# A change to a kernel

A Trainium2 kernel in Tile. Each change is traced through the code before it is run; then its result is given, and at the end why.

## The inputs

From the reference program:

~~~python
D_MODEL = 1024
BATCH = 1
SEQ = 1024
DEPTH = 1
A_HEAD_DIM = 64
A_WIDTH = D_MODEL // 2
A_HEADS = A_WIDTH // A_HEAD_DIM
CHUNK = 128
B_HEAD_DIM = 64
B_WIDTH = D_MODEL // 2
B_HEADS = B_WIDTH // B_HEAD_DIM
DILATED_PATTERNS = ((128, 1), (512, 4), (2048, 16))
BAND_BLOCK = 128
MIX_WIDTH = A_WIDTH + B_WIDTH
IN_COLS = 2 * A_WIDTH + 3 * B_WIDTH
N_EXPERTS = 32
TOP_K = 4
D_EXPERT = D_MODEL
SWIGLU_ALPHA = 1.702
SWIGLU_LIMIT = 7.0
MOE_BLOCK = 128
DN_ALPHA = (2 * DEPTH) ** 0.25
DN_BETA = (8 * DEPTH) ** -0.25
LN_EPS = 1e-5
kernel_name = "hybrid_sgu_dilated_attn_moe_deepnorm"
_first_inputs = setup_inputs
_narrow_inputs = setup_inputs
_drawn_inputs = setup_inputs
def setup_inputs(seed: int = 0) -> dict:
    key = jax.random.key(seed)
    ks = jax.random.split(key, 24)
    n = lambda i, shape: jax.random.normal(ks[i], shape, jnp.float32)
    L, D, E, F = DEPTH, D_MODEL, N_EXPERTS, D_EXPERT
    return {
        "x": n(0, (BATCH, SEQ, D)),
        "w_in": n(1, (L, D, IN_COLS)) * D ** -0.5,
        "sgu_w": n(2, (L, A_HEADS, CHUNK, CHUNK)) * CHUNK ** -0.5,
        "sgu_b": 1.0 + 0.02 * n(3, (L, A_HEADS, CHUNK)),
        "sgu_ln_g": 1.0 + 0.02 * n(4, (L, A_WIDTH)),
        "sgu_ln_b": 0.02 * n(5, (L, A_WIDTH)),
        "mix_norm_g": 1.0 + 0.02 * n(6, (L, MIX_WIDTH)),
        "w_out": n(7, (L, MIX_WIDTH, D)) * MIX_WIDTH ** -0.5 * DN_BETA,
        "ln1_g": 1.0 + 0.02 * n(8, (L, D)),
        "ln1_b": 0.02 * n(9, (L, D)),
        "w_router": n(10, (L, D, E)) * D ** -0.5,
        "b_router": 0.01 * n(11, (L, E)),
        "w_gate": n(12, (L, E, D, F)) * D ** -0.5,
        "b_gate": 0.01 * n(13, (L, E, F)),
        "w_up": n(14, (L, E, D, F)) * D ** -0.5,
        "b_up": 0.01 * n(15, (L, E, F)),
        "w_down": n(16, (L, E, F, D)) * F ** -0.5 * DN_BETA,
        "b_down": 0.01 * n(17, (L, E, D)),
        "ln2_g": 1.0 + 0.02 * n(18, (L, D)),
        "ln2_b": 0.02 * n(19, (L, D)),
    }
def setup_inputs(seed=0):
    import zlib
    import numpy as np
    out = dict(_first_inputs(seed))
    spreads = {}
    factors = {'sgu_b': 16.334,
     'sgu_ln_g': 24.293,
     'sgu_ln_b': 19.028,
     'mix_norm_g': 2.782,
     'b_router': 3.549,
     'b_gate': 22.644,
     'b_up': 33.251,
     'b_down': 8.0,
     'ln2_g': 8.482,
     'ln2_b': 8.272}
    for name, (base, spread) in spreads.items():
        noise = np.random.default_rng([zlib.crc32(name.encode()), seed]).standard_normal(out[name].shape)
        drawn = base * np.exp(spread * noise) if base else spread * noise
        out[name] = __import__('jax').numpy.asarray(drawn.astype(out[name].dtype))
    for name, factor in factors.items():
        out[name] = (out[name] * factor).astype(out[name].dtype)
    return out
def setup_inputs(seed=0):
    out = dict(_narrow_inputs(seed))
    wider = {'sgu_b': 3.96, 'sgu_ln_g': 3.68, 'sgu_ln_b': 4.17, 'ln2_g': 3.28, 'ln2_b': 3.28}
    for name, times in wider.items():
        mean = out[name].mean()
        out[name] = (mean + times * (out[name] - mean)).astype(out[name].dtype)
    return out
def setup_inputs(seed=0):
    import zlib
    import numpy as np
    out = dict(_drawn_inputs(seed))
    spreads = {}
    factors = {}
    for name, (base, spread) in spreads.items():
        noise = np.random.default_rng([zlib.crc32(name.encode()), seed]).standard_normal(out[name].shape)
        drawn = base * np.exp(spread * noise) if base else spread * noise
        out[name] = __import__('jax').numpy.asarray(drawn.astype(out[name].dtype))
    for name, factor in factors.items():
        out[name] = (out[name] * factor).astype(out[name].dtype)
    return out
~~~

## The kernel

This version passes the check below. Parts that the changes do not touch are left out, as marked.

~~~python
import math
from contextlib import ExitStack
import numpy as np
import concourse.bass as bass
import concourse.tile as tile
from concourse import mybir
from concourse.bass import ds
FT = mybir.dt.float32
FR = mybir.dt.float32r
BF = mybir.dt.bfloat16
I32 = mybir.dt.int32
U32 = mybir.dt.uint32
AF = mybir.ActivationFunctionType
OP = mybir.AluOpType
AX = mybir.AxisListType
PSUM = bass.MemoryType.PSUM
DRAM = bass.MemoryType.DRAM
T = 1024
D = 1024
P = 128
KT = D // P
NT = T // P
HEADS = 8
E = 32
TOPK = 4
SLOTS = 1152
DUMMY = 128
ALPHA = 2.0 ** 0.25
EPS = 1e-5
SWIGLU_ALPHA = 1.702
LIMIT = 7.0
GELU_C = math.sqrt(2.0 / math.pi)
# ... lines 33 to 40 stand in the diff
    j = np.arange(T)[None, :]
    d = (7 - j // P) * P + p - j % P
    mult = ((d <= 128).astype(np.float64) + ((d % 4 == 0) & (d <= 512)) + (d % 16 == 0)) * (d >= 0)
    tab = np.where(mult > 0, -np.log(np.maximum(mult, 1.0)), BIG)
    f = np.arange(P)[None, :]
    e64 = np.arange(64)[:, None]
    e32 = np.arange(E)[None, :]
    return {
        "c_tab": tab.astype(np.float32),
        "c_ident": (p == f).astype(np.float32),
        "c_le": (p <= f).astype(np.float32),
        "c_lt": (p < f).astype(np.float32),
        "c_dup": (e64 % E == e32).astype(np.float32),
        "c_ecol": np.arange(E, dtype=np.float32)[:, None],
        "c_caps": np.array(CAPS, np.float32)[:, None],
    }
def layer(tc, i, out, dbg=None):
    nc = tc.nc
    V, S, G, TE, SP = nc.vector, nc.scalar, nc.gpsimd, nc.tensor, nc.sync
    top = ExitStack()
    cp = top.enter_context(tc.tile_pool(name="consts", bufs=1))
    dp = top.enter_context(tc.tile_pool(name="scratch", bufs=1, space=DRAM))
    ab = dp.tile([8, P, T], FT, name="ab")
    hs = dp.tile([T + DUMMY, D], FT, name="hs")
    ys = dp.tile([T + DUMMY, D], FT, name="ys")
    table = dp.tile([E * SLOTS, 2], I32, name="table")
    def const(name, shape, src, dt=FT):
        t = cp.tile(shape, dt, name=name)
        G.dma_start(out=t, in_=src)
        return t
    ident = const("ident", [P, P], i["c_ident"])
# ... lines 72 to 74 left out
    perm = cp.tile([64, E], FT, name="perm")
    order = cp.tile([1, E], I32, name="order")
    ovf = cp.tile([1, 2 * MAXOV + 1], I32, name="ovf")
    def rsqrt(pool, v, n, tag):
        y = pool.tile([P, n], FT, name=tag + "_y", bufs=2)
        w = pool.tile([P, n], FT, name=tag + "_w", bufs=2)
        V.tensor_scalar(y.bitcast(I32), v.bitcast(I32), 1, None, op0=OP.arith_shift_right)
        V.tensor_scalar(y.bitcast(I32), y.bitcast(I32), -1, MAGIC, op0=OP.mult, op1=OP.add)
        for _ in range(3):
            V.tensor_tensor(w, y, y, op=OP.mult)
            V.scalar_tensor_tensor(w, w, -0.5, v, op0=OP.mult, op1=OP.mult)
            V.scalar_tensor_tensor(y, w, 1.5, y, op0=OP.add, op1=OP.mult)
        return y
    def split(hi, lo, src):
        S.activation(hi, src, AF.Copy)
        V.tensor_tensor(lo, src, hi.bitcast(FT), op=OP.subtract)
    def mm3(o, ah, al, bh, bl, start, stop):
        TE.matmul(o, ah, bh, start=start, stop=False)
        TE.matmul(o, ah, bl, start=False, stop=False)
        TE.matmul(o, al, bh, start=False, stop=stop)
# ... lines 95 to 97 left out
    with tc.tile_pool(name="a", bufs=1) as A, tc.tile_pool(name="ap", bufs=1, space=PSUM) as AP:
        xh, xl = [], []
        raw_of = {}
        def load_seg(g, s):
            off = {"q": 0, "k": 1024, "va": 2048, "vg": 3072, "u": 4096}[s]
            r = A.tile([P, KT, P], FT, name="raw", bufs=3)
            SP.dma_start(out=r, in_=i["w_in"][g][:, off:off + 1024])
            return r
        def load_w(g, s):
            r = load_seg(g, s)
            h = A.tile([P, KT, P], FR, name="wh", bufs=2)
            l = A.tile([P, KT, P], FR, name="wl", bufs=2)
            split(h, l, r)
            return h, l
        def load_v(g):
            h = A.tile([P, KT, 2, P], FR, name="vh")
            l = A.tile([P, KT, 2, P], FR, name="vl")
            for n, s in enumerate(("va", "vg")):
                r = load_seg(g, s)
                split(h[:, :, n, :], l[:, :, n, :], r)
            return h, l
        def load_x(k):
            r = A.tile([P, T], FT, name="raw", bufs=3)
# ... lines 121 to 130 left out
        G.dma_start(out=tab, in_=i["c_tab"])
        ws = A.tile([P, HEADS, P], FT, name="ws")
        G.dma_start(out=ws, in_=i["sgu_wT"])
        le = A.tile([P, P], FT, name="le")
        G.dma_start(out=le, in_=i["c_le"])
        V.tensor_tensor(ws, ws, le.unsqueeze(1).to_broadcast([P, HEADS, P]), op=OP.mult)
        lng = A.tile([P, 512], FT, name="lng")
        G.dma_start(out=lng, in_=i["sgu_ln_g"].to_broadcast([P, 512]))
        lnb = A.tile([P, 512], FT, name="lnb")
        G.dma_start(out=lnb, in_=i["sgu_ln_b"].to_broadcast([P, 512]))
# ... lines 141 to 193 left out
        def sgu(g, w):
            vn = vn_of.pop(g)
            at = A.tile([P, T], FT, name="t4", bufs=3)
            for half in range(2):
                u = A.tile([P, 512], FT, name="u2", bufs=2)
                gelu2(u, proj_T(w, half), [P, 512])
                ps = AP.tile([P, 4, P], FT, name="mm", bufs=2)
                for n in range(4):
                    for h in range(2):
                        TE.matmul(ps[h * 64:h * 64 + 64, n], vn[:, half * 4 + n, h * 64:h * 64 + 64],
                                  ws[:, g * 2 + h, :], start=True, stop=True)
                t = A.tile([P, 512], FT, name="t2", bufs=3)
                V.tensor_tensor(t.rearrange("p (n c) -> p n c", c=P), ps,
                                bs[:, g:g + 1, :].to_broadcast([P, 4, P]), op=OP.add)
                V.scalar_tensor_tensor(at[:, half * 512:half * 512 + 512], u, 0.5, t, op0=OP.mult, op1=OP.mult)
            add_sq(0, g, at)
        q_of, k_of = {}, {}
        def queries(g, w):
            qh = [A.tile([P, T], FR, name=f"qh{h}") for h in range(2)]
            ql = A.tile([P, T], FR, name="ql")
            for half in range(2):
                ps = proj_T(w, half)
                s = slice(half * 512, half * 512 + 512)
                for h in range(2):
                    c = slice(h * 64, h * 64 + 64)
                    for o in range(2):
                        S.activation(qh[h][o * 64:o * 64 + 64, s], ps[c], AF.Copy, scale=-0.125)
                    V.scalar_tensor_tensor(ql[c, s], ps[c], -0.125, qh[h][c, s].bitcast(FT),
                                           op0=OP.mult, op1=OP.subtract)
            q_of[g] = qh, ql
        def keys(g, w):
            ks = [A.tile([P, T], FR, name=f"ks{h}") for h in range(2)]
            for half in range(2):
                ps = proj_T(w, half)
                s = slice(half * 512, half * 512 + 512)
                for h in range(2):
                    c = slice(h * 64, h * 64 + 64)
                    o = slice(64 - h * 64, 128 - h * 64)
                    S.activation(ks[h][c, s], ps[c], AF.Copy)
                    V.tensor_tensor(ks[h][o, s], ps[c], ks[h][c, s].bitcast(FT), op=OP.subtract)
            k_of[g] = ks
        def attend(g):
            (qh, ql), ks, va = q_of[g], k_of[g], va_of[g]
            bt = A.tile([P, T], FT, name="t4", bufs=3)
            for qt in range(NT):
                n = (qt + 1) * P
                pts = []
                for h in range(2):
                    c = slice(h * 64, h * 64 + 64)
                    t = slice(qt * P, qt * P + P)
                    ps = AP.tile([P, T], FT, name="s", bufs=2)
                    for b in range(0, n, 512):
                        e = min(max(n, b + 256), b + 512)
                        TE.matmul(ps[:, b:e], qh[h][:, t], ks[h][:, b:e], start=True, stop=False)
                        TE.matmul(ps[:, b:e], ql[c, t], ks[h][c, b:e], start=False, stop=True)
                    pr = A.tile([P, T], FT, name="pr", bufs=2)
                    m = A.tile([P, 3], FT, name="m", bufs=4)
                    V.tensor_tensor_reduce(pr[:, :n], ps[:, :n], tab[:, T - n:], scale=1.0, scalar=3.0e38,
                                           op0=OP.add, op1=OP.min, accum_out=m[:, 0:1])
                    S.activation(pr[:, :n], pr[:, :n], AF.Exp, bias=m[:, 0:1], scale=-1.0, accum_out=m[:, 1:2])
                    V.reciprocal(m[:, 2:3], m[:, 1:2])
                    V.tensor_scalar(pr[:, :n], pr[:, :n], m[:, 2:3], None, op0=OP.mult)
                    pt = A.tile([P, T], FT, name="pt", bufs=3)
                    for b in range(0, n, 512):
                        e = min(n, b + 512)
                        tp = AP.tile([P, 512], FT, name="tp", bufs=1)
                        for o in range(b, e, P):
                            TE.transpose(tp[:, o - b:o - b + P], pr[:, o:o + P], ident)
                        S.activation(pt[:, b:e], tp[:, :e - b], AF.Copy)
                    pts.append(pt)
                po = AP.tile([P, P], FT, name="po", bufs=1)
                for kt in range(qt + 1):
                    for h in range(2):
                        TE.matmul(po[h * 64:h * 64 + 64], va[:, kt, h * 64:h * 64 + 64],
# ... lines 268 to 270 left out
        values(0, wv0)
        queries(0, load_w(0, "q"))
        keys(0, load_w(0, "k"))
        for g in range(1, 4):
            sgu(g - 1, load_w(g - 1, "u"))
            values(g, load_v(g))
            attend(g - 1)
            queries(g, load_w(g, "q"))
            keys(g, load_w(g, "k"))
# ... lines 280 to 291 stand in the diff
        SP.dma_start(out=table.rearrange("(p s) c -> p (s c)", p=96), in_=fill.rearrange("p s c -> p (s c)"))
        tok = B.tile([P, NT], I32, name="tok")
        G.iota(tok, pattern=[[P, NT]], base=0, channel_multiplier=1)
        ie_i = B.tile([P, E], I32, name="iei")
        G.iota(ie_i, pattern=[[1, E]], base=0, channel_multiplier=0)
        ie = B.tile([P, E], FT, name="ie")
        V.tensor_copy(ie, ie_i)
        lt = B.tile([P, P], FT, name="lt")
        G.dma_start(out=lt, in_=i["c_lt"])
        ltb = B.tile([P, P], BF, name="ltb")
        V.tensor_copy(ltb, lt)
        oneb = B.tile([P, P], BF, name="oneb")
        V.memset(oneb, 1.0)
        ones = B.tile([P, 2], FT, name="ones")
        V.memset(ones, 1.0)
        mg = B.tile([P, 8], FT, name="mg")
        G.dma_start(out=mg, in_=i["mix_g"])
        rows = {}
        for n, w in (("ln1_g", D), ("ln1_b", D), ("b_router", E)):
            rows[n] = B.tile([P, w], FT, name="r" + n)
# ... lines 312 to 317 stand in the diff
            SP.dma_start(out=r, in_=ab[k])
            w = B.tile([P, D], FT, name="wor", bufs=2)
            SP.dma_start(out=w, in_=i["w_out"][:, k, :])
            h = B.tile([P, T], FR, name=f"mh{k}")
            l = B.tile([P, T], FR, name=f"ml{k}")
            S.activation(h, r, AF.Copy, scale=mg[:, k:k + 1])
            V.scalar_tensor_tensor(l, r, mg[:, k:k + 1], h.bitcast(FT), op0=OP.mult, op1=OP.subtract)
            mh.append(h)
            ml.append(l)
            h = B.tile([P, D], FR, name=f"oh{k}")
            l = B.tile([P, D], FR, name=f"ol{k}")
            split(h, l, w)
            oh.append(h)
            ol.append(l)
        pss = BP.tile([P, 16, 2], FT, name="b", bufs=8)
        for x in range(2):
            for t in range(NT):
                TE.matmul(pss[:, x * NT + t, :], sq[x][:, t * P:t * P + P], ones, start=True, stop=True)
        ms = B.tile([P, 16], FT, name="ms")
        V.tensor_scalar(ms, pss[:, :, 0], 1.0 / 512, EPS, op0=OP.mult, op1=OP.add)
        rr = rsqrt(B, ms, 16, "rr")
        def mix(t):
            ps = [BP.tile([P, 512], FT, name="b", bufs=8) for _ in range(4)]
            c = slice(t * P, t * P + P)
            for x in range(2):
                for k in range(4):
                    for half in range(2):
                        d = slice(half * 512, half * 512 + 512)
                        mm3(ps[x * 2 + half], mh[x * 4 + k][:, c], ml[x * 4 + k][:, c],
                            oh[x * 4 + k][:, d], ol[x * 4 + k][:, d], k == 0, k == 3)
            return ps
        sels = []
        def norm_route(t, ps):
            xr = B.tile([P, D], FT, name="xr", bufs=2)
            SP.dma_start(out=xr, in_=i["x"][t * P:t * P + P])
            h = B.tile([P, D], FT, name="h", bufs=2)
            S.activation(xr, xr, AF.Copy, scale=ALPHA)
            st = B.tile([P, 2, 6], FT, name="st", bufs=2)
            for half in range(2):
                d = slice(half * 512, half * 512 + 512)
                V.scalar_tensor_tensor(xr[:, d], ps[half], rr[:, t:t + 1], xr[:, d], op0=OP.mult, op1=OP.add)
                V.scalar_tensor_tensor(xr[:, d], ps[2 + half], rr[:, NT + t:NT + t + 1], xr[:, d],
                                       op0=OP.mult, op1=OP.add)
                V.bn_stats(st[:, half], xr[:, d])
            mv = B.tile([P, 2], FT, name="mv", bufs=2)
            V.bn_aggr(mv, st)
            V.tensor_scalar(mv[:, 1:2], mv[:, 1:2], EPS, None, op0=OP.add)
            rs = rsqrt(B, mv[:, 1:2], 1, "rl")
            V.tensor_scalar(xr, xr, mv[:, 0:1], rs, op0=OP.subtract, op1=OP.mult)
# ... lines 367 to 375 stand in the diff
                for n in range(4):
                    k = q * 4 + n
                    TE.transpose(tp[:, n], h[:, k * P:k * P + P], ident)
                S.activation(hT[:, q * 4:q * 4 + 4], tp, AF.Copy)
            pl = BP.tile([P, P], FT, name="b", bufs=8)
            for k in range(KT):
                TE.matmul(pl[:E], wr[:, k, :], hT[:, k, :], start=k == 0, stop=k == KT - 1)
            lT = B.tile([E, P], FT, name="lT", bufs=2)
            V.tensor_copy(lT, pl[:E])
            pt = BP.tile([P, E], FT, name="b", bufs=8)
            TE.transpose(pt, lT, ident[:E, :E])
            lg = B.tile([P, E], FT, name="lg", bufs=2)
            V.tensor_tensor(lg, pt, rows["b_router"], op=OP.add)
            m8 = B.tile([P, 8], FT, name="m8", bufs=2)
            V.max(m8, lg)
            x8 = B.tile([P, 8], U32, name="x8", bufs=2)
            V.max_index(x8, m8, lg)
# ... lines 393 to 395 left out
            V.tensor_scalar(g4[:, 4:8], m8[:, :TOPK], m8[:, 0:1], None, op0=OP.subtract)
            den = B.tile([P, 2], FT, name="den", bufs=2)
            S.activation(g4[:, :4], g4[:, 4:8], AF.Exp, accum_out=den[:, 0:1])
            V.reciprocal(den[:, 1:2], den[:, 0:1])
            pay = B.tile([P, TOPK, 2], I32, name="pay", bufs=2)
            V.tensor_scalar(pay.bitcast(FT)[:, :, 1], g4[:, :4], den[:, 1:2], None, op0=OP.mult)
            V.tensor_copy(pay[:, :, 0], tok[:, t:t + 1].to_broadcast([P, TOPK]))
            sel = B.tile([P, 2, E], BF, name="sel", bufs=2)
            V.tensor_scalar(sel[:, 0], ie, xf[:, 0:1], None, op0=OP.is_equal)
            for j in range(1, TOPK):
                V.scalar_tensor_tensor(sel[:, 0], ie, xf[:, j:j + 1], sel[:, 0], op0=OP.is_equal, op1=OP.add)
            pp = BP.tile([P, E], FT, name="b", bufs=8)
            TE.matmul(pp, ltb, sel[:, 0], start=True, stop=t == 0)
            if t:
                TE.matmul(pp, oneb, sels[-1][:, 1], start=False, stop=True)
                V.tensor_tensor(sel[:, 1], sel[:, 0], sels[-1][:, 1], op=OP.add)
            else:
                V.tensor_copy(sel[:, 1], sel[:, 0])
            sels.append(sel)
            pos = B.tile([P, TOPK], FT, name="pos", bufs=2)
            junk = B.tile([P, E], FT, name="junk", bufs=2)
            for j in range(TOPK):
                V.scalar_tensor_tensor(junk, ie, xf[:, j:j + 1], pp, op0=OP.is_equal, op1=OP.mult,
                                       accum_out=pos[:, j:j + 1])
            dst = B.tile([P, TOPK], I32, name="dst", bufs=2)
            V.scalar_tensor_tensor(dst, xf, float(SLOTS), pos, op0=OP.mult, op1=OP.add)
            for j in range(TOPK):
                w = G.indirect_dma_start(
                    out=table, out_offset=bass.IndirectOffsetOnAxis(ap=dst[:, j:j + 1], axis=0),
                    in_=pay[:, j, :], in_offset=None)
# ... lines 426 to 431 stand in the diff
            nxt = mix(t + 1) if t + 1 < NT else None
            norm_route(t, prev)
            prev = nxt
        pc = BP.tile([P, E], FT, name="b", bufs=8)
        TE.matmul(pc, oneb, sels[-1][:, 1], start=True, stop=True)
        V.tensor_copy(cnt, pc[:64])
        key = B.tile([64, E], FT, name="key")
        V.scalar_tensor_tensor(key, pc[:64], float(E), ie[:64], op0=OP.mult, op1=OP.subtract)
        kc = B.tile([64, 4], FT, name="kc")
        jk = B.tile([64, E], FT, name="jk")
        V.scalar_tensor_tensor(jk, key, 1.0, dup, op0=OP.mult, op1=OP.mult, accum_out=kc[:, 0:1])
        V.tensor_scalar(jk, key, kc[:, 0:1], None, op0=OP.is_gt, op1=OP.add, accum_out=kc[:, 1:2])
        V.tensor_scalar(perm, ie[:64], kc[:, 1:2], None, op0=OP.is_equal)
        po = BP.tile([P, E], FT, name="b", bufs=8)
        TE.matmul(po[:1], ecol, perm[:E], start=True, stop=True)
# ... lines 447 to 450 left out
        V.scalar_tensor_tensor(jk[:E], cnt[:E], 1.0, dup[:E], op0=OP.mult, op1=OP.mult, accum_out=vc[:, 1:2])
        pr = BP.tile([E, 2], FT, name="b", bufs=8)
        TE.matmul(pr, perm[:E], vc[:, 0:2], start=True, stop=True)
        caps = B.tile([E, 1], FT, name="caps")
        G.dma_start(out=caps, in_=i["c_caps"])
        V.tensor_tensor(vc[:, 2:3], pr[:, 1:2], caps, op=OP.subtract)
        ij_i = B.tile([E, MAXOV], I32, name="iji")
        G.iota(ij_i, pattern=[[1, MAXOV]], base=0, channel_multiplier=0)
        ij = B.tile([E, MAXOV], FT, name="ij")
        V.tensor_copy(ij, ij_i)
        V.tensor_scalar(jk[:E, :8], ij[:, :8], 128.0, None, op0=OP.mult)
        V.tensor_scalar(jk[:E, 8:16], jk[:E, :8], vc[:, 2:3], None, op0=OP.is_lt, op1=OP.add, accum_out=vc[:, 3:4])
        pe = BP.tile([E, 2], FT, name="b", bufs=8)
        TE.matmul(pe, lt[:E, :E], vc[:, 3:5], start=True, stop=True)
        V.tensor_copy(vc[:, 5:6], pe[:, 0:1])
        V.tensor_tensor(vc[:, 6:7], vc[:, 5:6], vc[:, 3:4], op=OP.add)
        own = B.tile([E, MAXOV], FT, name="own")
        V.tensor_scalar(own, ij, vc[:, 5:6], None, op0=OP.is_ge)
        V.scalar_tensor_tensor(own, ij, vc[:, 6:7], own, op0=OP.is_lt, op1=OP.mult)
        vb = B.tile([E, 2], FT, name="vb")
        V.tensor_copy(vb[:, 0:1], pr[:, 0:1])
        V.scalar_tensor_tensor(vb[:, 1:2], vc[:, 5:6], -128.0, caps, op0=OP.mult, op1=OP.add)
        V.scalar_tensor_tensor(vb[:, 1:2], vb[:, 0:1], float(SLOTS), vb[:, 1:2], op0=OP.mult, op1=OP.add)
        px = BP.tile([1, 2, MAXOV], FT, name="b", bufs=8)
        for n in range(2):
            TE.matmul(px[:, n], vb[:, n:n + 1], own, start=True, stop=True)
        V.tensor_copy(ovf[:, 0:MAXOV], px[:, 0])
        V.scalar_tensor_tensor(ovf[:, MAXOV:2 * MAXOV], ij[:1], 128.0, px[:, 1], op0=OP.mult, op1=OP.add)
        pn = BP.tile([1, 2], FT, name="b", bufs=8)
        TE.matmul(pn, vc[:, 3:4], ones[:E], start=True, stop=True)
        V.tensor_copy(ovf[:, 2 * MAXOV:2 * MAXOV + 1], pn[:, 0:1])
        if dbg is not None and "table" in dbg:
            SP.dma_start(out=dbg["table"], in_=table)
            SP.dma_start(out=dbg["hs"], in_=hs)
            SP.dma_start(out=dbg["order"], in_=order)
            SP.dma_start(out=dbg["ovf"], in_=ovf)
    early.close()
    if dbg is not None and "table" in dbg:
        top.close()
# ... lines 490 to 509 stand in the diff
        V.memset(left, 0.0)
# ... lines 511 to 566 stand in the diff
            h = C.tile([P, 4, 512], FR, name="wh", bufs=3)
# ... lines 568 to 652 stand in the diff
    with tc.For_i(0, more, 1) as j:
        with tc.tile_pool(name="o", bufs=1) as O, tc.tile_pool(name="op", bufs=1, space=PSUM) as OPS:
            e = SP.value_load(ovf[0:1, ds(j, 1)], min_val=0, max_val=E - 1)
            row = SP.value_load(ovf[0:1, ds(j + MAXOV, 1)], min_val=0, max_val=E * SLOTS - P)
            tg = O.tile([P, 2], I32, name="tg")
            SP.dma_start(out=tg, in_=table[ds(row, P)])
# ... lines 659 to 667 stand in the diff
                for q in range(2):
                    tp = OPS.tile([P, 4, P], FT, name="b", bufs=8)
                    for n in range(4):
                        k = q * 4 + n
                        TE.transpose(tp[:, n], src[:, k * P:k * P + P], ident)
                    split(h[:, q * 4:q * 4 + 4], l[:, q * 4:q * 4 + 4], tp)
                return h, l
            def times(a, c0, cols):
                ps = OPS.tile([P, 512], FT, name="b", bufs=8)
                for kq in range(2):
                    raw = O.tile([P, 4, 512], FT, name="raw", bufs=3)
                    SP.dma_start(out=raw, in_=i["w_moe"][ds(e, 1), cols[kq]].rearrange("a p c -> p (a c)"))
                    h = O.tile([P, 4, 512], FR, name="wh", bufs=2)
                    l = O.tile([P, 4, 512], FR, name="wl", bufs=2)
                    split(h, l, raw)
                    for n in range(4):
                        k = kq * 4 + n
                        mm3(ps, a[0][:, k], a[1][:, k], h[:, n], l[:, n], k == 0, k == KT - 1)
                return ps
            xs = turned(x, "x")
            act = O.tile([P, D], FT, name="act")
            for half in range(2):
                d = slice(half * 512, half * 512 + 512)
                v = []
                for m in range(2):
                    ps = times(xs, e, [half * 4 + m, half * 4 + 2 + m])
                    t = O.tile([P, 512], FT, name="gu", bufs=2)
                    V.tensor_tensor(t, ps, bias[:, m, d], op=OP.add)
                    v.append(t)
                gu_chain(O, v[0], v[1], P, "t", act[:, d])
            as_ = turned(act, "a")
            o = O.tile([P, D], FT, name="out")
# ... lines 700 to 707 stand in the diff
        gb = []
        for n in ("ln2_g", "ln2_b"):
            t = Z.tile([P, D], FT, name="r" + n)
            G.dma_start(out=t, in_=i[n].to_broadcast([P, D]))
            gb.append(t)
        for t in range(NT):
            y = Z.tile([P, D], FT, name="y", bufs=8)
            SP.dma_start(out=y, in_=ys[t * P:t * P + P])
            st = Z.tile([P, 2, 6], FT, name="st", bufs=4)
# ... lines 717 to 720 left out
            V.tensor_scalar(mv[:, 1:2], mv[:, 1:2], EPS, None, op0=OP.add)
            rs = rsqrt(Z, mv[:, 1:2], 1, "r")
            V.tensor_scalar(y, y, mv[:, 0:1], rs, op0=OP.subtract, op1=OP.mult)
            V.tensor_tensor(y, y, gb[0], op=OP.mult)
            V.tensor_tensor(y, y, gb[1], op=OP.add)
            S.dma_start(out=out[t * P:t * P + P], in_=y)
    top.close()
def laid_out(i):
    x = i["x"][0]
    w = i["w_in"][0].reshape(KT, P, 5, 4, P)
    w = w[:, :, [2, 3, 4, 1, 0]].transpose(3, 1, 2, 0, 4)
    def chunks(m):
        m = m[0].reshape(E, 2, 4, P, 2, 512).transpose(4, 1, 0, 3, 2, 5)
        return m.reshape(2, 2, E, P, 2048)
    g, u, d = chunks(i["w_gate"]), chunks(i["w_up"]), chunks(i["w_down"])
    order = [m[h, q] for h in range(2) for q in range(2) for m in (g, u)]
    order += [d[h, q] for h in range(2) for q in range(2)]
    a = {
        "x": x,
        "xT": x.T.reshape(KT, P, T).transpose(1, 0, 2),
        "w_in": w.reshape(4, P, 5 * KT * P),
        "sgu_wT": i["sgu_w"][0].transpose(2, 0, 1),
        "sgu_b": i["sgu_b"][0].reshape(4, 2, P).transpose(1, 0, 2),
        "mix_g": i["mix_norm_g"][0].reshape(8, P).T,
# ... lines 745 to 751 stand in the diff
    a.update(constants())
    return {n: np.ascontiguousarray(v) for n, v in a.items()}
def kernel(**inputs):
    import concourse.bacc as bacc
    from concourse.bass_utils import run_bass_kernel_spmd
    nc = bacc.Bacc("TRN2", target_bir_lowering=False, num_devices=1)
    arrays, aps = {}, {}
    for n, a in laid_out({n: np.asarray(v) for n, v in inputs.items()}).items():
        arrays[f"in_{n}"] = a
        aps[n] = nc.dram_tensor(f"in_{n}", a.shape, mybir.dt.from_np(a.dtype), kind="ExternalInput").ap()
    out = nc.dram_tensor("out_0", (T, D), FT, kind="ExternalOutput").ap()
# ... lines 763 to 765 left out
    return r.results[0]["out_0"].reshape(1, T, D)
~~~

## The check

Each version is built for the chip and then run in the instruction-level simulator with its race detector on. The run must end, and the outputs must be finite and agree with the reference within bounds. A version can fail by a data race, a semaphore race, a deadlock, NaN or inf, wrong values, a read of memory that it has not written, or a refusal by the build. The simulator fills memory that was never written with NaN and refuses most reads of bytes that still belong to an earlier tile. Tile gives a tile its slot at its first write; tiles of one tag take their slots in the order in which the code first writes them, while other ready work may be reordered; a deadlock over slots is found when the kernel is built.

## Change 1, to the kernel above

~~~diff
--- before.py
+++ after.py
@@ -33,8 +33,8 @@
 GELU_K = 0.044715
 BIG = 1.0e30
 MAGIC = 0x5F3759DF
-CAPS = [256] * 5 + [192] * 11 + [128] * 15 + [64]
-ORDER = [r for pair in zip(range(16), range(31, 15, -1)) for r in pair]
+CAPS = [256, 240, 216, 208, 192, 184, 176, 168, 160, 152, 152, 144, 144, 140, 136] + [128] * 16 + [64]
+ORDER = [r for pair in zip(range(15), range(31, 16, -1)) for r in pair] + [16, 15]
 MAXOV = 64
 def constants():
     p = np.arange(P)[:, None]
@@ -280,12 +280,12 @@
         sgu(3, load_w(3, "u"))
         attend(3)
     with tc.tile_pool(name="b", bufs=1) as B, tc.tile_pool(name="bp", bufs=1, space=PSUM) as BP:
-        zero = B.tile([P, D], FT, name="zero")
+        zero = B.tile([P, D], FT, name="h", bufs=2)
         V.memset(zero, 0.0)
         for scr in (hs, ys):
             for n in range(DUMMY // P):
                 SP.dma_start(out=scr[T + n * P:T + (n + 1) * P], in_=zero)
-        fill = B.tile([96, E * SLOTS // 96, 2], I32, name="fill")
+        fill = B.tile([96, E * SLOTS // 96, 2], I32, name="y", bufs=2)
         G.memset(fill, 0)
         G.iota(fill[:, :, 0:1].rearrange("p s c -> p (s c)"), pattern=[[0, E * SLOTS // 96 // DUMMY], [1, DUMMY]],
                base=T, channel_multiplier=0)
@@ -312,6 +312,12 @@
             G.dma_start(out=rows[n], in_=i[n].to_broadcast([P, w]))
         wr = B.tile([P, KT, E], FT, name="wr")
         G.dma_start(out=wr, in_=i["w_router"])
+        br = B.tile([3 * E, D], FT, name="y", bufs=2)
+        for q in range(3):
+            G.dma_start(out=br[q * E:q * E + E], in_=i["b_down"])
+        bd = B.tile([3 * E, D], FR, name="bd")
+        S.activation(bd, br, AF.Copy)
+        V.tensor_tensor(bd[E:2 * E], br[E:2 * E], bd[E:2 * E].bitcast(FT), op=OP.subtract)
         mh, ml, oh, ol = [], [], [], []
         for k in range(8):
             r = B.tile([P, T], FT, name="ar", bufs=2)
@@ -367,9 +373,6 @@
             V.tensor_tensor(xr, xr, rows["ln1_g"], op=OP.mult)
             V.tensor_tensor(h, xr, rows["ln1_b"], op=OP.add)
             SP.dma_start(out=hs[t * P:t * P + P], in_=h)
-            y = B.tile([P, D], FT, name="y", bufs=2)
-            S.activation(y, h, AF.Copy, scale=ALPHA)
-            SP.dma_start(out=ys[t * P:t * P + P], in_=y)
             hT = B.tile([P, KT, P], FT, name="hT", bufs=2)
             for q in range(2):
                 tp = BP.tile([P, 4, P], FT, name="b", bufs=8)
@@ -426,6 +429,22 @@
                 for o in writes:
                     tc.declare_no_dep(w.ins, o.ins, reason="every slot is given once")
                 writes.append(w)
+            V.tensor_scalar(lg, lg, m8[:, 0:1], None, op0=OP.subtract)
+            S.activation(lg, lg, AF.Exp)
+            V.scalar_tensor_tensor(lg, lg, den[:, 1:2], sel[:, 0], op0=OP.mult, op1=OP.mult)
+            pg = BP.tile([E, P], FT, name="b", bufs=8)
+            TE.transpose(pg, lg, ident)
+            g3 = B.tile([3 * E, P], FR, name="g3", bufs=2)
+            S.activation(g3[0:E], pg, AF.Copy)
+            S.activation(g3[E:2 * E], pg, AF.Copy)
+            V.tensor_tensor(g3[2 * E:3 * E], pg, g3[0:E].bitcast(FT), op=OP.subtract)
+            y = B.tile([P, D], FT, name="y", bufs=2)
+            for half in range(2):
+                d = slice(half * 512, half * 512 + 512)
+                pb = BP.tile([P, 512], FT, name="b", bufs=8)
+                TE.matmul(pb, g3, bd[:, d], start=True, stop=True)
+                V.scalar_tensor_tensor(y[:, d], h[:, d], ALPHA, pb, op0=OP.mult, op1=OP.add)
+            SP.dma_start(out=ys[t * P:t * P + P], in_=y)
         writes = []
         prev = mix(0)
         for t in range(NT):
@@ -490,20 +509,20 @@
         return
     tv = table.rearrange("(e b p) c -> e b p c", e=E, p=P)
     def gu_chain(pool, gp, up, n, tag, dst, inside=False):
-        g = gp if inside else pool.tile([P, 512], FT, name=tag, bufs=4)
-        u = up if inside else pool.tile([P, 512], FT, name=tag, bufs=4)
-        s = pool.tile([P, 512], FT, name=tag, bufs=4)
+        g = gp if inside else pool.tile([P, 512], FT, name=tag, bufs=3)
+        u = up if inside else pool.tile([P, 512], FT, name=tag, bufs=3)
+        s = pool.tile([P, 512], FT, name=tag, bufs=3)
         V.tensor_scalar(g[:n], gp, LIMIT, None, op0=OP.min)
         S.activation(s[:n], g[:n], AF.Sigmoid, scale=SWIGLU_ALPHA)
         V.tensor_scalar(u[:n], up, -LIMIT, LIMIT, op0=OP.max, op1=OP.min)
         V.scalar_tensor_tensor(u[:n], u[:n], 1.0, g[:n], op0=OP.add, op1=OP.mult)
         V.tensor_tensor(dst[:n], u[:n], s[:n], op=OP.mult)
     with tc.tile_pool(name="c", bufs=1) as C, tc.tile_pool(name="cpsum", bufs=1, space=PSUM) as CP:
-        bhl = C.tile([64, 3, D], FR, name="bhl")
-        for n in range(3):
+        bhl = C.tile([64, 2, D], FR, name="bhl")
+        for n in range(2):
             br = C.tile([64, D], FT, name="raw", bufs=6)
             for q in range(2):
-                G.dma_start(out=br[q * E:q * E + E], in_=i["b_moe"][:, n * D:n * D + D])
+                G.dma_start(out=br[q * E:q * E + E], in_=i["b_gu"][:, n * D:n * D + D])
             S.activation(bhl[:, n], br, AF.Copy)
             V.tensor_tensor(bhl[E:64, n], br[E:64], bhl[E:64, n].bitcast(FT), op=OP.subtract)
         left = C.tile([64, P], FT, name="left")
@@ -511,56 +530,50 @@
         V.memset(left[:, 0:64], 1.0)
         onesr = C.tile([64, P], FT, name="onesr")
         V.memset(onesr, 1.0)
-        blocks = {}
-        class Block:
+        a1 = C.tile([P, KT, 256], FR, name="a1")
+        V.memset(a1.bitcast(FT), 0.0)
+        def bank(shape=(P, 512)):
+            return CP.tile(list(shape), FT, name="b", bufs=8)
+        class Job:
             pass
         def fetch(r):
-            cap = CAPS[r]
+            b = Job()
+            b.r, b.n = r, CAPS[r]
+            b.wide = b.n > P
             e = G.value_load(order[0:1, r:r + 1], min_val=0, max_val=E - 1)
-            nb = -(-cap // P)
+            nb = -(-b.n // P)
             tg = C.tile([P, nb, 2], I32, name="tg", bufs=4)
             G.dma_start(out=tg, in_=tv[ds(e, 1), 0:nb].rearrange("a b p c -> p (a b) c"))
-            res = []
-            for b in range(nb):
-                k = Block()
-                k.n = min(P, cap - b * P)
-                k.full = k.n == P
-                k.idx = tg[:k.n, b, 0:1]
-                k.gate = tg.bitcast(FT)[:k.n, b, 1:2]
-                k.x = C.tile([P, D], FT, name="xg", bufs=3)
+            if b.wide:
+                b.bias = C.tile([P, 16], FT, name="bias", bufs=2)
+                G.dma_start(out=b.bias, in_=i["b_guT"][ds(e, 1)].rearrange("a p c -> p (a c)"))
+            b.parts = []
+            for q in range(nb):
+                k = Job()
+                k.q, k.n = q, min(P, b.n - q * P)
+                k.idx = tg[:k.n, q, 0:1]
+                k.gate = tg.bitcast(FT)[:k.n, q, 1:2]
+                k.x = C.tile([P, D], FT, name="xg", bufs=2)
                 G.indirect_dma_start(out=k.x[:k.n], out_offset=None, in_=hs,
                                      in_offset=bass.IndirectOffsetOnAxis(ap=k.idx, axis=0))
-                res.append(k)
-            blocks[r] = res
-        def stationaries(k, src, tag, q):
-            n = k.n
-            tp = CP.tile([P, 4, n], FT, name="b", bufs=8)
+                b.parts.append(k)
+            return b
+        def turned(hi, lo, src, n):
+            tp = bank((P, 4, n))
             for j in range(4):
                 TE.transpose(tp[:, j], src(j), ident[:n, :n])
-            if k.full:
-                hi, lo = k.hl[tag][0][:, 4 * q:4 * q + 4], k.hl[tag][1][:, 4 * q:4 * q + 4]
-            else:
-                m = k.hl[tag][0]
-                hi, lo = m[:, 4 * q:4 * q + 4, 0:64], m[:, 4 * q:4 * q + 4, 64:128]
-            S.activation(hi, tp, AF.Copy)
-            V.tensor_tensor(lo, tp, hi.bitcast(FT), op=OP.subtract)
-        def room(k, tag, bufs):
-            if not hasattr(k, "hl"):
-                k.hl = {}
-            if k.full:
-                k.hl[tag] = [C.tile([P, KT, P], FR, name=tag + s, bufs=bufs) for s in "hl"]
-            else:
-                k.hl[tag] = [C.tile([P, KT, P], FR, name=tag + "p", bufs=2 if tag == "x" else 1)]
-        def prepare(r):
-            for k in blocks[r]:
-                room(k, "x", 3)
+            split(hi, lo, tp)
+        def prepare(b):
+            n = b.n
+            b.X = C.tile([P, KT, 2 * n], FR, name="xw" if b.wide else "xt", bufs=1 if b.wide else 2)
+            for k in b.parts:
                 for q in range(2):
-                    stationaries(k, lambda j: k.x[:k.n, (4 * q + j) * P:(4 * q + j + 1) * P], "x", q)
-                if k.full and k is not blocks[r][0]:
-                    k.oh = blocks[r][0].oh
-                    continue
-                k.oh = C.tile([64, P], FR, name="oh" if k.full else "ohp", bufs=3)
-                V.tensor_scalar(k.oh, onesr if k.full else left, perm[:, r:r + 1], None, op0=OP.mult)
+                    c = slice(4 * q, 4 * q + 4)
+                    turned(b.X[:, c, k.q * P:k.q * P + k.n], b.X[:, c, n + k.q * P:n + k.q * P + k.n],
+                           lambda j: k.x[:k.n, (4 * q + j) * P:(4 * q + j + 1) * P], k.n)
+            if not b.wide:
+                b.oh = C.tile([64, P], FR, name="oh", bufs=2)
+                V.tensor_scalar(b.oh, onesr if n == P else left, perm[:, b.r:b.r + 1], None, op0=OP.mult)
         def weights(e, c):
             raw = C.tile([P, 4, 512], FT, name="raw", bufs=6)
             SP.dma_start(out=raw, in_=i["w_moe"][ds(e, 1), c].rearrange("a p c -> p (a c)"))
@@ -568,85 +581,114 @@
             l = C.tile([P, 4, 512], FR, name="wl", bufs=3)
             split(h, l, raw)
             return h, l
-        def block_mm(ps, k, tag, w, kq, last):
-            m = k.hl[tag]
-            for j in range(4):
-                kk = kq * 4 + j
-                end = last and j == 3
-                if k.full:
-                    mm3(ps, m[0][:, kk], m[1][:, kk], w[0][:, j], w[1][:, j], False, end)
-                else:
-                    TE.matmul(ps, m[0][:, kk], w[0][:, j], start=False, stop=False)
-                    TE.matmul(ps, m[0][:, kk], w[1][:, j], start=False, stop=end)
-        def begin(k, n, half):
-            ps = CP.tile([P, 512], FT, name="b", bufs=8)
-            TE.matmul(ps, k.oh, bhl[:, n, half * 512:half * 512 + 512], start=True, stop=False)
-            return ps
-        def gate_up(r, e, half):
-            ps = {}
-            for kq in range(2):
-                for m in range(2):
-                    w = weights(e, half * 4 + kq * 2 + m)
-                    for bi, k in enumerate(blocks[r]):
-                        if kq == 0:
-                            ps[bi, m] = begin(k, m, half)
-                        block_mm(ps[bi, m], k, "x", w, kq, kq == 1)
-            for bi, k in enumerate(blocks[r]):
-                k.act = getattr(k, "act", {})
-                a = k.act[half] = C.tile([P, 512], FT, name="act", bufs=4)
-                g, u = ps[bi, 0], ps[bi, 1]
-                if not k.full:
-                    g2 = C.tile([P, 512], FT, name="t", bufs=4)
-                    u2 = C.tile([P, 512], FT, name="t", bufs=4)
-                    for o, p2 in ((g2, g), (u2, u)):
-                        S.activation(o[:64], p2[64:128], AF.Copy)
-                        V.tensor_tensor(o[:64], o[:64], p2[:64], op=OP.add)
-                    g, u = g2, u2
-                gu_chain(C, g[:k.n], u[:k.n], k.n, "t", a, not k.full)
-        def turn(r, half):
-            for k in blocks[r]:
-                if half == 0:
-                    room(k, "a", 2)
-                stationaries(k, lambda j: k.act[half][:k.n, j * P:j * P + P], "a", half)
-        def down(r, e):
-            for k in blocks[r]:
+        def folded(ps, n, lo):
+            t = C.tile([P, 512], FT, name="t", bufs=3)
+            S.activation(t[:n], ps[lo:lo + n], AF.Copy)
+            V.tensor_tensor(t[:n], t[:n], ps[:n], op=OP.add)
+            return t
+        def gate_up(b, e, half):
+            n, ps, v = b.n, [], []
+            for m in range(2):
+                p = bank()
+                TE.matmul(p, b.oh, bhl[:, m, half * 512:half * 512 + 512], start=True, stop=False)
+                for kq in range(2):
+                    h, l = weights(e, half * 4 + kq * 2 + m)
+                    for j in range(4):
+                        x, end = b.X[:, kq * 4 + j], kq == 1 and j == 3
+                        if n == P:
+                            mm3(p, x[:, :P], x[:, P:], h[:, j], l[:, j], False, end)
+                        else:
+                            TE.matmul(p, x, h[:, j], start=False, stop=False)
+                            TE.matmul(p, x, l[:, j], start=False, stop=end)
+                v.append(p if n == P else folded(p, n, 64))
+            b.act[half] = C.tile([P, 512], FT, name="act", bufs=3)
+            gu_chain(C, v[0][:n], v[1][:n], n, "t", b.act[half], n < P)
+        def gate_up_wide(b, e, half):
+            n, v = b.n, []
+            for m in range(2):
+                p = [bank() for _ in range(4)]
+                for kq in range(2):
+                    h, l = weights(e, half * 4 + kq * 2 + m)
+                    for f in range(4):
+                        c = slice(f * P, f * P + P)
+                        for j in range(4):
+                            k = kq * 4 + j
+                            TE.matmul(p[f][:, :2 * n], h[:, j, c], b.X[:, k], start=k == 0, stop=False)
+                            TE.matmul(p[f][:, :256], l[:, j, c], b.X[:, k, :256], start=False, stop=k == KT - 1)
+                t = C.tile([P, 1024], FT, name="tw", bufs=3)
+                for f in range(4):
+                    x2 = C.tile([P, 256], FT, name="sb", bufs=3)
+                    S.activation(x2[:, :n], p[f][:, n:2 * n], AF.Copy)
+                    c = m * 8 + half * 4 + f
+                    V.scalar_tensor_tensor(t[:, f * n:f * n + n], p[f][:, :n], b.bias[:, c:c + 1], x2[:, :n],
+                                           op0=OP.add, op1=OP.add)
+                t = t[:, :4 * n]
+                if m == 0:
+                    V.tensor_scalar(t, t, LIMIT, None, op0=OP.min)
+                    s = C.tile([P, 1024], FT, name="tw", bufs=3)[:, :4 * n]
+                    S.activation(s, t, AF.Sigmoid, scale=SWIGLU_ALPHA)
+                v.append(t)
+            g, u = v
+            V.tensor_scalar(u, u, -LIMIT, LIMIT, op0=OP.max, op1=OP.min)
+            V.scalar_tensor_tensor(u, u, 1.0, g, op0=OP.add, op1=OP.mult)
+            V.tensor_tensor(u, u, s, op=OP.mult)
+            u = u.rearrange("p (f n) -> p f n", f=4)
+            c = slice(half * 4, half * 4 + 4)
+            for k in b.parts:
+                o, w = k.q * P, k.n
+                split(k.A[:, c, 0:w], k.A[:, c, k.lo:k.lo + w], u[:, :, o:o + w])
+        def room(b):
+            b.act = {}
+            for k in b.parts:
+                k.lo = 64 if k.n <= 64 else P
+                k.A = a1 if k.q else C.tile([P, KT, 256], FR, name="a0", bufs=2)
+        def turn(b, half):
+            if not b.wide:
+                k = b.parts[0]
+                c = slice(half * 4, half * 4 + 4)
+                turned(k.A[:, c, 0:k.n], k.A[:, c, k.lo:k.lo + k.n],
+                       lambda j: b.act[half][:k.n, j * P:j * P + P], k.n)
+        def down(b, e):
+            for k in b.parts:
                 k.o = C.tile([P, D], FT, name="o", bufs=2)
             for half in range(2):
                 d = slice(half * 512, half * 512 + 512)
-                ps = {}
+                ps = [bank() for _ in b.parts]
                 for kq in range(2):
-                    w = weights(e, 8 + half * 2 + kq)
-                    for bi, k in enumerate(blocks[r]):
-                        if kq == 0:
-                            ps[bi] = begin(k, 2, half)
-                        block_mm(ps[bi], k, "a", w, kq, kq == 1)
-                for bi, k in enumerate(blocks[r]):
-                    if k.full:
-                        S.activation(k.o[:, d], ps[bi], AF.Copy, scale=k.gate)
-                    else:
-                        t = C.tile([P, 512], FT, name="t", bufs=4)
-                        S.activation(t[:64], ps[bi][64:128], AF.Copy)
-                        V.tensor_tensor(t[:64], t[:64], ps[bi][:64], op=OP.add)
-                        S.activation(k.o[:64, d], t[:64], AF.Copy, scale=k.gate)
-            for k in blocks.pop(r):
+                    h, l = weights(e, 8 + half * 2 + kq)
+                    for k, p in zip(b.parts, ps):
+                        for j in range(4):
+                            kk = kq * 4 + j
+                            a, first, end = k.A[:, kk], kk == 0, kk == KT - 1
+                            if k.lo == P:
+                                mm3(p[:k.n], a[:, :k.n], a[:, P:P + k.n], h[:, j], l[:, j], first, end)
+                            else:
+                                TE.matmul(p[:64 + k.n], a[:, :64 + k.n], h[:, j], start=first, stop=False)
+                                TE.matmul(p[:64 + k.n], a[:, :64 + k.n], l[:, j], start=False, stop=end)
+                for k, p in zip(b.parts, ps):
+                    S.activation(k.o[:k.n, d], p[:k.n] if k.lo == P else folded(p, k.n, 64)[:k.n], AF.Copy,
+                                 scale=k.gate)
+            for k in b.parts:
                 G.indirect_dma_start(out=ys, out_offset=bass.IndirectOffsetOnAxis(ap=k.idx, axis=0),
                                      in_=k.o[:k.n], in_offset=None, compute_op=OP.add)
-        fetch(ORDER[0])
-        prepare(ORDER[0])
+        b = fetch(ORDER[0])
+        prepare(b)
         last = None
         for n, r in enumerate(ORDER):
             e = SP.value_load(order[0:1, r:r + 1], min_val=0, max_val=E - 1)
-            if n + 1 < E:
-                fetch(ORDER[n + 1])
-            gate_up(r, e, 0)
+            nxt = fetch(ORDER[n + 1]) if n + 1 < E else None
+            room(b)
+            gu = gate_up_wide if b.wide else gate_up
+            gu(b, e, 0)
             if last is not None:
                 turn(last[0], 1)
                 down(*last)
-            if n + 1 < E:
-                prepare(ORDER[n + 1])
-            gate_up(r, e, 1)
-            turn(r, 0)
-            last = r, e
+            if nxt is not None:
+                prepare(nxt)
+            gu(b, e, 1)
+            turn(b, 0)
+            last = b, e
+            b = nxt
         turn(last[0], 1)
         down(*last)
     more = nc.values_load(ovf[0:1, 2 * MAXOV:2 * MAXOV + 1], min_val=0, max_val=MAXOV)
@@ -659,9 +701,9 @@
             x = O.tile([P, D], FT, name="x")
             G.indirect_dma_start(out=x, out_offset=None, in_=hs,
                                  in_offset=bass.IndirectOffsetOnAxis(ap=tg[:, 0:1], axis=0))
-            bias = O.tile([P, 3, D], FT, name="bias")
+            bias = O.tile([P, 2, D], FT, name="bias")
             SP.dma_start(out=bias.rearrange("p a c -> p (a c)"),
-                         in_=i["b_moe"][ds(e, 1)].to_broadcast([P, 3 * D]))
+                         in_=i["b_gu"][ds(e, 1)].to_broadcast([P, 2 * D]))
             def turned(src, tag):
                 h = O.tile([P, KT, P], FR, name=tag + "h")
                 l = O.tile([P, KT, P], FR, name=tag + "l")
@@ -700,8 +742,7 @@
             for half in range(2):
                 d = slice(half * 512, half * 512 + 512)
                 ps = times(as_, e, [8 + half * 2, 9 + half * 2])
-                V.tensor_tensor(o[:, d], ps, bias[:, 2, d], op=OP.add)
-                S.activation(o[:, d], o[:, d], AF.Copy, scale=tg.bitcast(FT)[:, 1:2])
+                S.activation(o[:, d], ps, AF.Copy, scale=tg.bitcast(FT)[:, 1:2])
             G.indirect_dma_start(out=ys, out_offset=bass.IndirectOffsetOnAxis(ap=tg[:, 0:1], axis=0),
                                  in_=o, in_offset=None, compute_op=OP.add)
     with tc.tile_pool(name="z", bufs=1) as Z:
@@ -745,7 +786,9 @@
         "w_out": i["w_out"][0].reshape(8, P, D).transpose(1, 0, 2),
         "w_router": i["w_router"][0].reshape(KT, P, E).transpose(1, 0, 2),
         "w_moe": np.stack(order, 1),
-        "b_moe": np.concatenate([i["b_gate"][0], i["b_up"][0], i["b_down"][0]], 1),
+        "b_gu": np.concatenate([i["b_gate"][0], i["b_up"][0]], 1),
+        "b_guT": np.concatenate([i["b_gate"][0], i["b_up"][0]], 1).reshape(E, 16, P).transpose(0, 2, 1),
+        "b_down": i["b_down"][0],
     }
     for n in ("sgu_ln_g", "sgu_ln_b", "ln1_g", "ln1_b", "ln2_g", "ln2_b", "b_router"):
         a[n] = i[n]
~~~

### Trace

1. The hunks, in order:
 - CAPS and ORDER get new values. They feed `c_caps`, slot counts and block sizes.
 - `zero` moves to tag `h` and `fill` to tag `y`.
 - `br` (tag `y`) and `bd` [96, D] FR are added and read `b_down`.
 - The early `y` store is removed.
 - At the end of `norm_route` gates are rebuilt in `lg`, transposed to `pg`, split into `g3`, multiplied by `bd`, and `y` is stored.
 - `gu_chain` has bufs 3; `bhl` has two planes.
 - The expert loop is rewritten: tags `xw`, `xt`, `a0`, fixed `a1`, `tw`, `sb`, `bias`.
 - The overflow loop drops the down bias.
 - Host arrays `b_gu`, `b_guT`, `b_down` are added.

2. CAPS has 15 + 16 + 1 = 32 entries. ORDER has 15 pairs (0..14 with 31..17) and then 16, 15: all 32 ranks once. Does the overflow start still fit? For cap 140 and count 1024, 884 left over gives 7 blocks, ending at row 1036 of 1152. For cap 256, 768 gives 6 blocks, ending at 1024. The main loop covers rows below cap, the overflow those from cap.

3. Could a block starting at row 140 scatter twice to one dummy row? `fill` gives T + (s mod 128), and 1152 and 384 are multiples of 128. Any 128 consecutive slots have distinct dummies. Unique.

4. Tags in pool B. `fill` is 384·2·4 = 3072 B in a 4096 B slot of `y`; `br` takes the other, and the first loop `y` reuses a slot after its readers. `zero` is read by two DMAs before its `h` slot returns. Space: 4096 and 3072 leave, 4096 (`bd`) and 1024 (`g3`) come, so the pool shrinks.

5. Bias product. `bd` rows 0-31 and 64-95 are rounded b, rows 32-63 are b minus rounded b. `g3` rows 0-31 and 32-63 are rounded gates, rows 64-95 the rest. The K = 96 product is hi·hi + hi·lo + lo·hi. Starts 0, 32 and 64 are quadrant starts; the subtraction has one PSUM input. Gates are exp(lg − max)·(1/den)·sel, the same as `pay`. `lg` is overwritten after `V.max_index` read it, an ordering Tile tracks. `y` = ALPHA·h + pb is right once the down outputs lose their bias, which both the main and overflow paths do.

6. PSUM in B: `mix(t + 1)` holds 4 banks and `prev` frees 4 after the first STTs. Then `tp`, `pl`, `pt`, `pp`, `pg`, `pb` come one after another, each freed by its evacuation. Does `pg` wait on something behind it? Its operand `lg` needs `m8`, `sel` and `den`, all earlier. No cycle.

7. Wide path, rank 0, n = 256: X is [P, 8, 512], hi in 0:256, lo in 256:512. `h[:, j, c]` against X writes 512 columns, exactly one bank; `l` against `[:256]` adds low weight times hi. Rank 14, n = 136: 272 columns, and `:256` also adds lo·lo into columns 136:256, folded later by `x2`; harmless and slightly more exact. Only the first matmul of each bank has start=True and it covers all 2n columns. Stop falls on the 256-column matmul; the Trainium skill's PSUM page says last_mm has no observable effect.

8. Layout: chunk half*4+kq*2+m matches `order`. `b_guT` has column m*8+half*4+f with feature f*128+p. `u` is already transposed, so `k.A[:, half*4+f, token]` is the stationary that down needs. `turn` rightly skips wide jobs.

9. Part 1 of rank 13 (n = 144) has w = 16: hi in 0:16, lo in 64:80, and the matmul reads `a[:, :80]`. Who wrote 16:64? The memset of all of `a1`, and rank 0 with w = 128. Stale values are finite and land on rows 16..63, which `folded` does not read. Part 1 of rank 3 (w = 80) uses 0:80 and 128:208, both written. Rank 31 (n = 64) fills 0:128 of `a0` and reads those.

10. Can two wide jobs share `a1`? Wide ranks 0..14 always alternate with narrow ones, so down of a wide job finishes its code before the next wide job writes `a1`.

11. Slots. `a0`: `last` and `b` hold 2 of 2; the older one was read by its `down` before. `xw`, 1 slot: the next wide `prepare` follows both halves of the previous wide job. `xt`: b and nxt, 2 of 2, at 17, 16, 15. `xg`: two parts are fetched after the previous `prepare`. `tw`: t, s, t are three; the next half waits on earlier readers only. `t`: two folded plus s are three. `act`: at most 2 live. `tg`: three jobs of 4. PSUM: two groups of four in the wide path, drained in order. No cycle.

12. Space of pool C, in bytes: bhl 8192, raw 49152, left and onesr 1024, a1 8192, tg and bias about 256, xg 8192, xw 16384, xt 16384, oh 1024, wh and wl 49152, t 6144, act 6144, tw 12288, sb 3072, a0 16384, o 8192. The total is 210176. The skill's SBUF page gives about 208 KiB, leaving about 2,600. Printed constants are ident 512, perm 128, order 128, ovf 516; `dup`, `ecol` and `cnt`, whose creation is left out, are 32 columns or fewer where used. About 1.6 KiB in all, so it fits narrowly.

13. `V.memset(a1.bitcast(FT), 0.0)` writes a tile that FR matmuls read. Does the build object to an unrounded writer? Zero needs no rounding, and rank 0 rewrites all 256 columns through `split` before any read. The Trainium skill does not say; no printed line makes it a refusal.

14. Operands: transposes of 8 or 12 rows use `ident[:n, :n]`; down outputs have 72 to 128 rows from partition 0; folded reads start at 64. `e` is loaded separately on G for `b_guT` and the table, and on SP for weights. All legal.

15. Nothing found fails. The riskiest new access is the partly rewritten `a1` read in `down`, closed by the full memset and by rows n..63 never being read. What remains is the tight space sum and the builder's view of that memset. A pass is expected.

Verdict before the run: it passes the check (chance of passing: 82 in 100).

### Result

The version passed the check.

## Why change 1 passed

A near version was refused by the build:

~~~text
ValueError: Not enough space for pool "b" with 202.46875 kb per partition, max_allocated=0 in MemoryType.SB. There was 198.28125 kb per partition left
  Pool allocated at kernel.py:282
  line 807, in kernel: layer(tc, aps, out)
  line 768, in layer: top.close()
~~~

From that version to this one:

~~~diff
--- before.py
+++ after.py
@@ -281,10 +281,10 @@
         attend(3)
     with tc.tile_pool(name="b", bufs=1) as B, tc.tile_pool(name="bp", bufs=1, space=PSUM) as BP:
-        zero = B.tile([P, D], FT, name="zero")
+        zero = B.tile([P, D], FT, name="h", bufs=2)
         V.memset(zero, 0.0)
         for scr in (hs, ys):
             for n in range(DUMMY // P):
                 SP.dma_start(out=scr[T + n * P:T + (n + 1) * P], in_=zero)
-        fill = B.tile([96, E * SLOTS // 96, 2], I32, name="fill")
+        fill = B.tile([96, E * SLOTS // 96, 2], I32, name="y", bufs=2)
         G.memset(fill, 0)
         G.iota(fill[:, :, 0:1].rearrange("p s c -> p (s c)"), pattern=[[0, E * SLOTS // 96 // DUMMY], [1, DUMMY]],
~~~

The easiest place to break was SBUF in pool `b`. The change adds `bd` (4096 B per partition) and two slots of `g3` (2 × 512 = 1024 B), 5120 B in all.

What keeps it right is that `zero` is now `B.tile([P, D], FT, name="h", bufs=2)` and `fill` is `B.tile([96, E * SLOTS // 96, 2], I32, name="y", bufs=2)`. They borrow slots that `norm_route` needs anyway, so their own 4096 + 3072 = 7168 B vanish. The pool shrinks by 2048 B.

The near version kept `name="zero"` and `name="fill"` and was refused: 202.46875 kb wanted, 198.28125 left, 4.1875 over. Taking off 7.0 gives 195.46875, which fits with 2.8125 to spare. The same arithmetic puts the old kernel at 197.46875.

The borrowing is safe because the tiles die early: `zero` feeds only the dummy-row stores, `fill` only the `table` store, and `br` only `bd`. Later `h` and `y` tiles wait for those readers through Tile's slot releases. The deciding rule comes from the message: a pool must fit in what is left.

On a chip. No chip run of this version is shown, and a pass in the simulator leaves that open.

The trace in hindsight. The forecast was right. Step 4 decided it: it counted 4096 and 3072 leaving, 4096 and 1024 coming, and saw each borrowed slot released by its readers. It formed no total, so it did not show how thin the room was. Step 9 is false in "rank 13 (n = 144) has w = 16": `CAPS[13]` is 140, so w is 12 and the read is `a[:, :76]`; 144 belongs to ranks 11 and 12. Its conclusion stands, since rows 12 to 63 are not read. Step 12 rested partly on left-out constants, and step 13 on an unknown build rule. The pass settles both doubts for the build: pool `c` fits, and the memset of `a1` through `bitcast(FT)` is accepted.

To carry over. When a change adds resident tiles to a nearly full SBUF pool, sum the bytes that leave and arrive per tag, and check that a short-lived tile given a later tile's tag fits its slot and has all its readers before the reuse.
